# A change to a kernel

A Trainium2 kernel in Tile. Each change is traced through the code before it is run; then its result is given, and at the end why.

## The inputs

From the reference program:

~~~python
D_MODEL = 1024
BATCH = 1
SEQ = 256
DEPTH = 1
GRID_W = 64
CTX_LEN = 256
D_FOURIER = 512
F_GROUPS = 4
F_GROUP_DIM = D_FOURIER // F_GROUPS
D_RNN = 1024
RNN_HEADS = 8
RNN_BLOCK = D_RNN // RNN_HEADS
CONV_W = 4
CONV_LEFT = 2
LRU_C = 8.0
COL_R0 = D_FOURIER
COL_G0 = COL_R0 + D_RNN
COL_M0 = COL_G0 + D_RNN
D_IN = COL_M0 + 2 * D_MODEL
N_EXPERTS = 32
TOP_K = 4
D_EXPERT = 1024
SWIGLU_ALPHA = 1.702
SWIGLU_LIMIT = 7.0
MOE_BLOCK = 256
EPS = 1e-6
kernel_name = "hybrid_fnet_rglru_moe_dit_block"
_drawn_inputs = setup_inputs
def setup_inputs(seed: int = 0) -> dict:
    key = jax.random.key(seed)
    ks = jax.random.split(key, 32)
    f32 = jnp.float32
    nrm = lambda k, s, sc: jax.random.normal(k, s, f32) * sc
    u = jax.random.uniform(ks[16], (DEPTH, 2, D_RNN), f32, 0.9, 0.999)
    a0 = u ** (1.0 / LRU_C)
    lru_lambda = jnp.log(a0) - jnp.log1p(-a0)
    return {
        "x": nrm(ks[0], (BATCH, SEQ, D_MODEL), 1.0),
        "c": nrm(ks[1], (BATCH, D_MODEL), 1.0),
        "ctx": nrm(ks[2], (BATCH, CTX_LEN, D_MODEL), 1.0),
        "c_ctx": nrm(ks[3], (D_MODEL,), 1.0),
        "w_ada": nrm(ks[4], (DEPTH, D_MODEL, 6 * D_MODEL), 0.5 * D_MODEL ** -0.5),
        "b_ada": nrm(ks[5], (DEPTH, 6 * D_MODEL), 0.01),
        "norm1": 1.0 + nrm(ks[6], (DEPTH, D_MODEL), 0.02),
        "w_in": nrm(ks[7], (DEPTH, D_MODEL, D_IN), D_MODEL ** -0.5),
        "conv_w": nrm(ks[8], (DEPTH, CONV_W, D_RNN), CONV_W ** -0.5),
        "conv_b": nrm(ks[9], (DEPTH, D_RNN), 0.01),
        "gate_a_w": nrm(ks[10], (DEPTH, 2, RNN_HEADS, RNN_BLOCK, RNN_BLOCK), RNN_BLOCK ** -0.5),
        "gate_a_b": nrm(ks[11], (DEPTH, 2, D_RNN), 0.01),
        "gate_x_w": nrm(ks[12], (DEPTH, 2, RNN_HEADS, RNN_BLOCK, RNN_BLOCK), RNN_BLOCK ** -0.5),
        "gate_x_b": nrm(ks[13], (DEPTH, 2, D_RNN), 0.01),
        "lru_lambda": lru_lambda,
        "w_fourier": nrm(ks[14], (DEPTH, D_FOURIER, D_MODEL), D_FOURIER ** -0.5),
        "w_rnn": nrm(ks[15], (DEPTH, D_RNN, D_MODEL), D_RNN ** -0.5),
        "w_out": nrm(ks[17], (DEPTH, D_MODEL, D_MODEL), D_MODEL ** -0.5),
        "norm2": 1.0 + nrm(ks[18], (DEPTH, D_MODEL), 0.02),
        "w_router": nrm(ks[19], (DEPTH, D_MODEL, N_EXPERTS), D_MODEL ** -0.5),
        "b_router": nrm(ks[20], (DEPTH, N_EXPERTS), 0.01),
        "w_gu": nrm(ks[21], (DEPTH, N_EXPERTS, D_MODEL, 2 * D_EXPERT), D_MODEL ** -0.5),
        "b_gu": nrm(ks[22], (DEPTH, N_EXPERTS, 2 * D_EXPERT), 0.01),
        "w_down": nrm(ks[23], (DEPTH, N_EXPERTS, D_EXPERT, D_MODEL), D_EXPERT ** -0.5),
        "b_down": nrm(ks[24], (DEPTH, N_EXPERTS, D_MODEL), 0.01),
        "norm_f": 1.0 + nrm(ks[25], (D_MODEL,), 0.02),
    }
def setup_inputs(seed=0):
    import zlib
    import numpy as np
    out = dict(_drawn_inputs(seed))
    spreads = {}
    factors = {'norm1': 5.685,
     'conv_b': 3.313,
     'gate_a_b': 42.756,
     'gate_x_b': 33.135,
     'norm2': 13.02,
     'b_router': 31.158,
     'b_gu': 46.303,
     'b_down': 193.925,
     'norm_f': 22.294}
    for name, (base, spread) in spreads.items():
        noise = np.random.default_rng([zlib.crc32(name.encode()), seed]).standard_normal(out[name].shape)
        drawn = base * np.exp(spread * noise) if base else spread * noise
        out[name] = __import__('jax').numpy.asarray(drawn.astype(out[name].dtype))
    for name, factor in factors.items():
        out[name] = (out[name] * factor).astype(out[name].dtype)
    return out
~~~

## The kernel

This version passes the check below. Parts that the changes do not touch are left out, as marked.

~~~python
import math
from contextlib import ExitStack
import numpy as np
import concourse.bass as bass
import concourse.tile as tile
from concourse import mybir
from concourse._compat import with_exitstack
import concourse._compat as _compat
def _quiet(msg, *args, **kwargs):
    pass
_compat.warn_once_per_call_stack = _quiet
_compat.log.warn_once_per_call_stack = _quiet
F32 = mybir.dt.float32
F32R = mybir.dt.float32r
BF = mybir.dt.bfloat16
I32 = mybir.dt.int32
U32 = mybir.dt.uint32
AF = mybir.ActivationFunctionType
OP = mybir.AluOpType
AX = mybir.AxisListType
ET = mybir.EngineType
P = 128
T = 256
D = 1024
KD = D // P
DF = 512
NE = 32
TOPK = 4
FE = 1024
CAP = 64
MORE = 32
BOTH = CAP + MORE
EPS = 1e-6
ALPHA = 1.702
LIMIT = 7.0
SLOT = 2048
NSLOT = 19
NT2K = 8
CW = 256
LAST = NE
FIRST = 2
BIG = 3e38
LA = 4
WIDTH = 6
LAG = 0.5
ROOM = 1.7
SLACK = 0.5
SPARE = 2
ORDER = "g0 G0 a g1 a R1 M0 four0 a four1 G1 G2 g2 G3 a a a g3 R2 M1 a a M2 a g4 M3 M4 a g5 R3 a M5 M6 a a a g6 a g7 M7 f0 f1 f2 a r0 f3 r1 r2 r3 o0 o1 o2 o3"
KEEP = "777777775763354513242122"
BIAS = 8
HEAD = "ada0 R0 ada1 ada2 ada3 F0 ada4 F1 ada5 ada6 ada7"
STEPS = "p0 s0 l0 R0 p1 n0 s1 l1 p2 s2 l2 F0 p3 mR01 s3 mR02 l3 p4 mF02 F1 s4 mR03 mF03 l4 p5 mR04 s5 p6 mF14 l5 s6 p7 mF05 l6 mF15 s7 mR06 mF06 l7 mF07 mF17 mR07"
SPLIT = {"R0": "APVP", "F0": "VPVP", "F1": "APVP"}
WARM = 10
HEAD_END = 54.0
STEP = {"R": 5.1, "F": 2.6, "g": 2.6, "G": 2.6, "M": 2.6, "f": 2.6, "r": 2.6, "o": 2.6, "four": 2.6, "ada": 0.9}
def order_of(text):
    n = 0
    for w in text.split():
        if w == "a":
            yield "ada", n
            n += 1
        else:
            yield w.rstrip("0123456789"), int(w[-1])
S_C, S_CC, S_N1, S_N2, S_CW, S_CB, S_GA, S_GX, S_LAM, S_END = 0, 8, 16, 24, 32, 64, 72, 88, 104, 120
C_ID, C_UT, C_IO, C_END = 0, 128, 256, 512
B_CH, B_END = 512, 768
N_C = T // 2 + 1
@with_exitstack
def block_kernel(ctx: ExitStack, tc: tile.TileContext, x, cx, small, b_ada, w_ada0, w_ada, w_in, gate_w,
                 w_f, w_r, w_o, w_rt, b_rt, w_gu, b_gu, w_dn, b_dn, nf, c_a, c_b, out):
    nc = tc.nc
    V, S, G, PE = nc.vector, nc.scalar, nc.gpsimd, nc.tensor
    per = ctx.enter_context(tc.tile_pool(name="per", bufs=1))
    tmp = ctx.enter_context(tc.tile_pool(name="tmp", bufs=1))
    rng = ctx.enter_context(tc.tile_pool(name="rng", bufs=NSLOT))
    psp = ctx.enter_context(tc.tile_pool(name="psp", bufs=8, space=bass.MemoryType.PSUM))
    ctx.enter_context(tc.manual_schedule())
    def bank():
        return psp.tile([P, 512], F32, name="bank")
    def t2k(dt=F32):
        return tmp.tile([P, 512], dt, name="t2k", bufs=NT2K)
    def extra(name, shape=(P, 8 * 67)):
        return tmp.tile(list(shape), F32, name=name)
    def square_sum(src, acc):
        junk = tmp.tile([P, src.shape[-1]], BF, name="t2k", bufs=NT2K)
        S.activation(junk, src, AF.Square, accum_out=acc)
    now = [0.0]
    tf = {"A": 0.0, "V": 0.0, "P": 0.0, "D": 0.0}
    at = {}
    def book(e, cost, after=0.0):
        tf[e] = max(tf[e], now[0], after) + cost
        return tf[e]
    def least(after=0.0, **cost):
        return min(cost, key=lambda e: max(tf[e], now[0], after) + cost[e])
    free = [NSLOT]
    held = {}
    todo = []
    def slot(name, dt=F32):
        assert free[0] > 0, name
        free[0] -= 1
        t = rng.tile([P, SLOT], dt, name="slot")
        held[name] = t
        return t
    def drop(*names):
        for name in names:
            del held[name]
            free[0] += 1
    def load(name, src, a):
        t = slot(name)
        nc.sync.dma_start(out=t.rearrange("p (a f) -> p a f", a=a) if a > 1 else t, in_=src)
        at[name] = book("D", 2.92) + 2.0
    def pump(keep=0):
        while todo and free[0] > keep:
            load(*todo.pop(0))
    def get(name, a):
        while name not in held:
            load(*todo.pop(0))
        return held[name].rearrange("p (a f) -> p a f", a=a)
    w_of = {"R": (w_in, 2), "F": (w_in, 0), "G": (w_in, 6), "M": (w_in, 10), "r": (w_r, 0), "o": (w_o, 0)}
    seq = []
    for n, c in order_of(ORDER):
        seq.extend([((n, c), j) for j in range(1 if n in ("g", "four", "ada") else 2)])
    for w in HEAD.split():
        n, c = w.rstrip("0123456789"), int(w[-1])
        if n == "ada":
            todo.append((w, w_ada0[c], 1))
        else:
            todo.append((w, w_of[n][0][w_of[n][1] + c], 1))
    for it, j in seq:
        c = it[1]
# ... lines 133 to 149 left out
    ca = per.tile([P, C_END], F32, name="ca")
    nc.sync.dma_start(out=ca, in_=c_a)
    ident = ca[:, C_ID:C_ID + P]
    before = ca[:, C_UT:C_UT + P]
    iota1 = ca[:, C_IO:C_IO + T]
    xs = per.tile([P, 2, D], F32, name="xs")
# ... lines 156 to 160 left out
    b0 = t2k()[:2 * KD, :P]
# ... lines 162 to 164 left out
    def ada_bias(g):
        b4 = t2k()[:4]
        nc.sync.dma_start(out=b4, in_=b_ada[4 * g:4 * g + 4])
        return b4
    def hilo(hi, lo, src, n, after=0.0):
        ca, cv = 0.1 + 0.00083 * n, 0.1 + 0.00052 * n
        if least(after, A=ca, V=cv) == "A":
# ... lines 172 to 177 left out
        if least(t, V=cv, P=cp + LAG) == "V":
# ... lines 179 to 182 left out
    def mm3(p, l, r, start, stop):
        PE.matmul(p, lhsT=l[0], rhs=r[0], start=start, stop=False, skip_group_check=True)
        PE.matmul(p, lhsT=l[0], rhs=r[1], start=False, stop=False, skip_group_check=True)
        PE.matmul(p, lhsT=l[1], rhs=r[0], start=False, stop=stop, skip_group_check=True)
    pt = bank()
    PE.transpose(pt[:, :S_END], sm, ident[:S_END, :S_END])
    smT = per.tile([P, S_END], F32, name="smT")
    V.tensor_copy(smT, pt[:, :S_END])
    sg = tmp.tile([P, 16], F32, name="sg")
    S.activation(sg, smT[:, S_C:S_C + 16], AF.Sigmoid)
    sil = tmp.tile([P, KD, 32], F32, name="ct")
# ... lines 194 to 196 left out
    def rstd_of(ss, n):
        v = tmp.tile([P, 4, 4], F32, name="rs", bufs=3)[:, :, :n]
        V.tensor_scalar(v[:, 0], ss, 0.25 / D, 0.25 * EPS, op0=OP.mult, op1=OP.add)
        S.activation(v[:, 1], v[:, 0], AF.Sqrt)
        V.reciprocal(v[:, 2], v[:, 1])
        for t in range(n):
            V.scalar_tensor_tensor(v[:, 3, t:t + 1], v[:, 2, t:t + 1], v[:, 0, t:t + 1], v[:, 1, t:t + 1],
                                   op0=OP.mult, op1=OP.add)
        V.reciprocal(v[:, 3], v[:, 3])
        return v[:, 3]
    lam = smT[:, S_LAM:S_END]
    sp = per.tile([P, 2, 16], F32, name="sp")
    lw = tmp.tile([P, 4, 16], F32, name="lw")
# ... lines 210 to 228 left out
    ss = tmp.tile([P, 4], F32, name="ss", bufs=2)
# ... lines 230 to 235 left out
    rs = rstd_of(ss, 4)
    def normed(o):
        for t in range(2):
            S.activation(hx[:, t, o], xs[:, t, o], AF.Copy, scale=rs[:, t:t + 1])
        for t in range(2):
            V.tensor_scalar(hc[:, t, o], hc[:, t, o], rs[:, 2 + t:3 + t], None, op0=OP.mult)
    normed(slice(0, 2 * P))
    def ada_step(p, n, k):
        w = get(f"ada{n}", 4)
        for j in range(4):
            PE.matmul(p[32 * j:32 * j + 32], lhsT=sil[:, k, :], rhs=w[:, j], start=k == 0, stop=False,
                      skip_group_check=True)
        drop(f"ada{n}")
    def ada_end(p, b4, m):
        for j in range(4):
            PE.matmul(p[32 * j:32 * j + 32], lhsT=ident[0:4, j:j + 1].to_broadcast([4, 32]), rhs=b4,
                      start=False, stop=True, skip_group_check=True)
        S.activation(m, p, AF.Copy)
        return m
    def ada_cols(m):
        p = bank()
        for c in range(4):
            PE.transpose(p[:, c * P:(c + 1) * P], m[:, c * P:(c + 1) * P], ident)
        return p.rearrange("p (c v j r) -> p c v j r", c=4, v=2, j=2)
    def ada_row(m, j, dst, scale=1.0):
        p = bank()
        PE.matmul(p, lhsT=ident[:, 32 * j:32 * j + 1].to_broadcast([P, P]), rhs=m, start=True, stop=True)
        S.activation(dst, p, AF.Copy, scale=scale)
# ... lines 264 to 274 left out
        at[it, j] = hilo(t[:, 0], t[:, 1], raw, D, at.get(key, 0.0))
# ... lines 276 to 280 left out
    def hparts(k, i, o=0, n=T):
        return [h[:, k, o:o + n] for h in hT[i]]
    def pe_R(c, ks):
        if ks[0] == 0:
            bk_of["R", c] = [bank(), bank()]
        for k in ks:
            t = sp_of[("R", c), k // 4]
            for i in range(2):
                for a in range(2):
                    mm3(bk_of["R", c][i][:, a * T:(a + 1) * T], [t[:, s, k % 4, i * P:(i + 1) * P] for s in range(2)],
                        hparts(k, a), k == 0 and a == 0, k == KD - 1)
    def pe_w(it, j, acts):
        if j == 0:
            bk_of[it] = bank()
        t = sp_of[it, j]
        for k in range(4 * j, 4 * j + 4):
            for i in range(2):
                mm3(bk_of[it][:, i * T:(i + 1) * T], [t[:, s, k % 4, i * P:(i + 1) * P] for s in range(2)], acts(k),
                    k == 0 and i == 0, k == KD - 1)
    def pe_t(it, ks, acts):
        if ks[0] == 0:
            bk_of[it] = bank()
        for k in ks:
            t = sp_of[it, k // 4]
            for i in range(2):
                mm3(bk_of[it][:, i * T:(i + 1) * T], acts(k, i), [t[:, s, k % 4] for s in range(2)],
                    k == 0 and i == 0, k == KD - 1)
    def pe_f(it, j):
        if j == 0:
            bk_of[it] = bank()
        t = sp_of[it, 0]
        for g in range(4):
            mm3(bk_of[it][:, j * T:(j + 1) * T], [t[:, s, g, j * P:(j + 1) * P] for s in range(2)],
                [yTs[:, s, g] for s in range(2)], g == 0 and j == 0, g == 3)
    def two(p):
        return p.rearrange("p (a t) -> p a t", a=2)
    Z, U, A, L, GP, PG = {}, {}, {}, {}, {}, {}
    yl = None
    def tap(j, h):
        return smT[:, S_CW + j * KD + h:S_CW + j * KD + h + 1]
    def conv_z(c):
        ub = per.tile([P, 2, 512], F32, name="row")
# ... lines 323 to 334 left out
    def conv_u(h):
        e = V
        at["u", h] = book("V", 2.7, at["z", h])
        z, u = Z.pop(h), U[h]
        e.tensor_copy(z[:, 1:4, 0:2], z[:, 0:3, 64:66])
        e.tensor_copy(z[:, 0:3, 66:67], z[:, 1:4, 2:3])
        uu = u.rearrange("p (r l) -> p r l", r=8)
        e.tensor_scalar(uu, z[:, :, 0:64], tap(0, h), smT[:, S_CB + h:S_CB + h + 1], op0=OP.mult, op1=OP.add)
        for j in (1, 2, 3):
            e.scalar_tensor_tensor(uu, z[:, :, j:j + 64], tap(j, h), uu, op0=OP.mult, op1=OP.add)
    def gate_split(h):
        gw, us = [t2k(F32R), t2k(F32R)], [t2k(F32R), t2k(F32R)]
        key = f"gates{h // 4}"
        t = hilo(gw[0], gw[1], get(key, 4)[:, h % 4], 512, at[key])
        if h % 4 == 3:
            drop(key)
        at[("g", h), 0] = max(t, hilo(us[0], us[1], U[h], 512, at["u", h]))
        GP[h] = gw, us
    def pe_gates(h):
        gw, us = GP.pop(h)
        PG[h] = []
        for d in range(2):
            for i in range(2):
                p = bank()
                o = (2 * i + d) * P
                mm3(p, [g[:, o:o + P] for g in gw], us, True, True)
                PG[h].append(p)
    def lru_gates(h):
        if h % 2 == 0:
            L["a"] = slot(f"La{h}").rearrange("p (h d t) -> p h d t", h=2, d=2)
        A[h] = L["a"][:, h % 2]
        l = L[h] = slot(f"L{h}").rearrange("p (a d t) -> p a d t", a=2, d=2)
        for d in range(2):
            for i, s0 in ((0, S_GA), (1, S_GX)):
                c = s0 + d * KD + h
                S.activation(l[:, i, d], PG[h][2 * d + i], AF.Sigmoid, bias=smT[:, c:c + 1])
                t = book("A", 0.6)
            at["t", h] = book("P", 1.25, t)
            G.tensor_mul(l[:, 1, d], l[:, 1, d], U[h])
    def lru_decay(h):
        l = L[h]
        for d in range(2):
            c = d * KD + h
            S.activation(A[h][:, d], l[:, 0, d], AF.Exp, scale=sp[:, 1, c:c + 1])
            S.activation(l[:, 0, d], l[:, 0, d], AF.Tanh, scale=sp[:, 0, c:c + 1])
            at["d", h] = book("A", 1.25)
    def lru_sqrt(c):
        for h in (2 * c, 2 * c + 1):
            S.activation(L[h][:, 0], L[h][:, 0], AF.Sqrt)
            at["s", h] = book("A", 1.6)
    def lru_scan(h, d):
        l = L[h]
        V.scalar_tensor_tensor(l[:, 0, d], A[h][:, d], 1.0, l[:, 0, d], op0=OP.add, op1=OP.mult)
        V.tensor_mul(l[:, 0, d], l[:, 0, d], l[:, 1, d])
        a, b, y = A[h][:, d], l[:, 0, d], l[:, 1, d]
        if d == 0:
            V.tensor_tensor_scan(y, a, b, 0.0, op0=OP.mult, op1=OP.add)
        else:
            V.tensor_tensor_scan(y[:, T - 1::-1], a[:, T - 1::-1], b[:, T - 1::-1], 0.0, op0=OP.mult, op1=OP.add)
            V.tensor_tensor_scan(y[:, 2 * T - 1:T - 1:-1], a[:, 2 * T - 1:T - 1:-1], b[:, 2 * T - 1:T - 1:-1],
                                 y[:, 0:1], op0=OP.mult, op1=OP.add)
        at["sc", h, d] = book("V", 2.8)
    def lru_out(h):
        nonlocal yl
        l = L[h]
        if yl is None:
            yl = slot("yl").rearrange("p (k t) -> p k t", k=KD)
        e, n, cost = (V, "V", 0.4) if least(V=0.4, P=0.8) == "V" else (G, "P", 0.8)
        at["y", h] = book(n, cost, at["sc", h, 1])
        e.tensor_add(yl[:, h], l[:, 1, 0, T:], l[:, 1, 1, T:])
        drop(f"L{h}")
        if h % 2:
            drop(f"La{h - 1}")
# ... lines 408 to 443 left out
    def merge_slot(i):
        if i not in mg:
            mg[i] = slot(f"mg{i}").rearrange("p (k t) -> p k t", k=KD)
        return mg[i]
# ... lines 448 to 450 left out
    def add(level, needs, engines, f, *args):
        units.append((level, len(at) + len(units), needs, engines, f, args))
        units.sort(key=lambda u: u[0])
    def run_unit(force=False):
        for u in units:
            if all(k in at and (force or at[k] <= now[0] + SLACK) for k in u[2]) \
                    and (force or min(tf[e] for e in u[3]) < now[0] + ROOM):
                units.remove(u)
                u[4](*u[5])
                return True
        return False
    ada_p, ada_b = {}, {}
    g1b = None
    mod2 = per.tile([P, 2, KD], F32, name="mod2")
    wrt = tmp.tile([P, KD, NE], F32, name="gw")
    ss2 = tmp.tile([P, 2, 4], F32, name="ss2")
    pl = []
    def tokens(k, t):
        return hparts(k, 1, t * P, P)
    def x_half(k):
        return hparts(k, 1)
    def pre(it, j):
        n, c = it
        if n == "g":
            gate_split(c)
        elif n in w_of or n == "f":
            split_half(it, j)
    def mid(it, j):
# ... lines 479 to 483 left out
        elif n in "GM":
# ... lines 485 to 495 left out
        elif n == "ada":
# ... lines 497 to 501 left out
            if k == KD - 1:
                m = per.tile([P, 512], F32, name="m2") if g == 2 else t2k()
# ... lines 504 to 507 left out
        elif n in w_of:
            drop(f"{n}{c}s{j}")
    def ys_part(q):
        nonlocal ysp
        if not ysp:
            ysp = [slot(f"ys{s}", F32R).rearrange("p (k t) -> p k t", k=KD) for s in range(2)]
        o = slice(4 * q, 4 * q + 4)
        e, n, cost = (V, "V", 1.2) if least(V=1.2, P=2.3) == "V" else (G, "P", 2.3)
        e.tensor_mul(gl[:, o], gl[:, o], yl[:, o])
        at["ys", q] = hilo(ysp[0][:, o], ysp[1][:, o], gl[:, o], D, book(n, cost))
        if q:
            drop("gl", "yl")
# ... lines 520 to 605 left out
    ones = per.tile([P, P], F32, name="ones")
    V.memset(ones, 1.0)
    lb = per.tile([P, NE], F32, name="lb")
    bt = per.tile([3 * NE, 2 * FE], BF, name="bt")
    sel = per.tile([3 * NE, NE], BF, name="sel")
    brt = per.tile([1, NE], F32, name="brt")
    iota0 = per.tile([P, NE], F32, name="iota0")
    V.tensor_scalar(iota0, iota1[:, :NE], -1.0, None, op0=OP.add)
    def bias_load():
        raw = slot("bias")
        at["bias"] = book("D", 2.5) + 2.0
        for g in range(3):
            nc.sync.dma_start(out=raw[g * NE:(g + 1) * NE], in_=b_gu)
        V.tensor_add(sel, ident[:3 * NE, :NE], ident[:3 * NE, NE:2 * NE])
        V.tensor_add(sel, sel, ident[:3 * NE, 2 * NE:3 * NE])
# ... lines 621 to 633 left out
    def router_tables():
        p = bank()
        for k in range(KD):
            PE.matmul(p[:, :NE], lhsT=mod2[:, 0, k:k + 1].to_broadcast([P, P]), rhs=wrt[:, k, :],
                      start=k == 0, stop=False)
        PE.matmul(p[:, :NE], lhsT=ones[0:1, :], rhs=brt, start=False, stop=True)
        V.tensor_copy(lb, p[:, :NE])
        V.tensor_mul(wrt, wrt, mod2[:, 1].unsqueeze(2).to_broadcast([P, KD, NE]))
    def residual(c, p):
        s = slice(c * CW, (c + 1) * CW)
        q = t2k()
        for t in range(2):
            V.tensor_mul(q[:, t * T:(t + 1) * T], p[:, t], g1b[c // 2][:, (c % 2) * CW:(c % 2 + 1) * CW])
            V.tensor_add(xs[:, t, s], xs[:, t, s], q[:, t * T:(t + 1) * T])
            square_sum(xs[:, t, s], ss2[:, t, c:c + 1])
    lq = {}
    def logits_t(c, engines="V"):
        q = lq[c] = t2k()
        n = 2 * T // len(engines)
        pT = [bank()[:, :n] for _ in engines]
        for i in range(4):
            t, o = i // 2, i * P
            PE.transpose(pT[o // n][:, o % n:o % n + P], xs[:, t, (2 * c + i % 2) * P:(2 * c + i % 2 + 1) * P], ident)
        for i, e in enumerate(engines):
            if e == "A":
                S.activation(q[:, i * n:(i + 1) * n], pT[i], AF.Copy)
            else:
                V.tensor_copy(q[:, i * n:(i + 1) * n], pT[i])
    def logits(c):
        if not pl:
            pl.extend([bank(), bank()])
        q = lq.pop(c)
        for t in range(2):
            for i in range(2):
                k = 2 * c + i
                PE.matmul(pl[t][:, :NE], lhsT=q[:, (2 * t + i) * P:(2 * t + i + 1) * P], rhs=wrt[:, k, :],
                          start=k == 0, stop=k == KD - 1)
    def may_pre(it):
        return it[0] != "g" or at.get(("u", it[1]), 1e9) <= now[0] + 1.0
# ... lines 673 to 686 left out
    sel2 = tmp.tile([P, 2], F32, name="sel2")
    V.tensor_reduce(sel2, ident.rearrange("p (j r) -> p r j", j=4)[:, :2], op=OP.add, axis=AX.X)
    mod = per.tile([P, 2, 2, KD], F32, name="mod")
    def warm(n):
        p = bank()
        for _ in range(n):
            PE.matmul(p[:, :P], lhsT=ident, rhs=ident, start=True, stop=True)
    bc = tmp.tile([P, 2 * KD], F32, name="bc")
# ... lines 695 to 726 left out
    def low(c):
        v = hp.pop(c)
        for a in range(2):
            V.tensor_sub(hT[a][1][:, c], v[:, a * T:(a + 1) * T], hT[a][0][:, c])
# ... lines 731 to 736 left out
    def head_mm(it, c):
        ks = range(n_of[it], c + 1)
        n_of[it] = c + 1
        if it[0] == "R":
            pe_R(it[1], ks)
        else:
            pe_t(it, ks, tokens)
# ... lines 744 to 766 left out
                (V if b == "V" else G).tensor_sub(t[:, 1], raw[:, 4 * j:4 * j + 4], t[:, 0])
# ... lines 768 to 783 left out
    made = set()
    def prepare(n, force=False):
        for s in left[:n]:
            if s not in made and (force or may_pre(s[0]) and free[0] > SPARE):
                pre(*s)
                made.add(s)
    def ripe(s):
        return (s in made or s[0][0] in ("four", "ada")) and all(at.get(k, 1e9) <= now[0] + SLACK for k in needs(*s))
# ... lines 792 to 830 left out
    g2b = per.tile([P, D], F32, name="row")
# ... lines 832 to 838 left out
    lg = per.tile([P, 2, NE + TOPK], F32, name="lg")
    G.memset(lg[:, :, NE:], -BIG)
    v8 = per.tile([P, 2, 8], F32, name="v8")
    mr = per.tile([P, 2, NE + TOPK], F32, name="mr")
    msk = per.tile([P, 2, NE], F32, name="msk")
    wts = per.tile([P, 2, NE], F32, name="wts")
    pos = per.tile([P, 2, NE], F32, name="pos")
    ex = per.tile([P, 2, 4], F32, name="ex")
    sq = tmp.tile([P, 2], F32, name="sq")
    V.tensor_reduce(sq, ss2, op=OP.add, axis=AX.X)
# ... lines 849 to 855 left out
        V.max(out=v8[:, t], in_=lg[:, t, :NE])
    V.memset(v8[:, :, TOPK:], -BIG)
    for t in range(2):
        V.match_replace(out=mr[:, t], in_to_replace=v8[:, t], in_values=lg[:, t], imm_value=BIG)
    V.tensor_scalar(msk, mr[:, :, :NE], BIG, None, op0=OP.is_equal)
    PE.matmul(p[:, :NE], lhsT=before, rhs=msk[:, 0], start=True, stop=True)
    PE.matmul(p[:, NE:2 * NE], lhsT=before, rhs=msk[:, 1], start=True, stop=False)
    PE.matmul(p[:, NE:2 * NE], lhsT=ones, rhs=msk[:, 0], start=False, stop=True)
    for t in range(2):
        PE.matmul(pc[0:1, :NE], lhsT=ones[:, 0:1], rhs=msk[:, t], start=t == 0, stop=t == 1)
    V.scalar_tensor_tensor(pos, p[:, :2 * NE].rearrange("p (t e) -> p t e", t=2), 1.0, msk, op0=OP.add, op1=OP.mult)
    cnt = per.tile([1, NE], I32, name="cnt")
    def col(a, t, e):
        return a[:, t, e:e + 1] if e != "x" else cols[:, (2 if a is wts else 0) + t:(2 if a is wts else 0) + t + 1]
    def pick(e, s0, n):
        gm = tmp.tile([P, 2, BOTH], F32, name="gm", bufs=2)[:, :, :n]
        for t in range(2):
            V.tensor_scalar(gm[:, t], iota1[:, s0:s0 + n], col(pos, t, e), rs2[:, t:t + 1],
                            op0=OP.is_equal, op1=OP.mult)
        return gm
    def gather(gm, tiles):
        n = gm.shape[-1]
        ps = [bank(), bank()]
        xT = [t[:, k % 4 * n:(k % 4 + 1) * n] for t in tiles for k in range(4)]
        for k in range(KD):
            p = ps[k // 4][:, k % 4 * n:(k % 4 + 1) * n]
            for t in range(2):
                PE.matmul(p, lhsT=xs[:, t, k * P:(k + 1) * P], rhs=gm[:, t], start=t == 0, stop=t == 1)
        for k in range(KD):
            p = ps[k // 4][:, k % 4 * n:(k % 4 + 1) * n]
            if k % 2:
                S.activation(xT[k], p, AF.Identity, bias=mod2[:, 0, k:k + 1], scale=mod2[:, 1, k:k + 1])
            else:
                V.tensor_scalar(xT[k], p, mod2[:, 1, k:k + 1], mod2[:, 0, k:k + 1], op0=OP.mult, op1=OP.add)
        return xT
    def gate_banks(n):
        w = FE * n // P
        if n == 32:
            p = bank()
            return [p[:, :w], p[:, w:]]
        return [bank()[:, :w], bank()[:, :w]]
    def gate_up(e, ps, xT, n, ks):
        m = P // n
        w = FE // m
        for k in ks:
            wt = held[f"gu{e}.{k}"]
            for i, p in enumerate(ps):
                for j in range(m):
                    PE.matmul(p[j * n:(j + 1) * n], lhsT=xT[k], rhs=wt[:, i * FE + j * w:i * FE + (j + 1) * w],
                              start=k == 0 and (i == 0 or m == 2), stop=False, skip_group_check=True)
    def gate_bias(e, ps, n):
        one = sel[:, e:e + 1] if e != "x" else selx
        m = P // n
        w = FE // m
        for i, p in enumerate(ps):
            for j in range(m):
                PE.matmul(p[j * n:(j + 1) * n], lhsT=one.to_broadcast([3 * NE, n]),
                          rhs=bt[:, i * FE + j * w:i * FE + (j + 1) * w], start=False, stop=True,
                          skip_group_check=True)
    def swiglu(ps, g, s, u):
        w = ps[0].shape[-1]
        g, s, u = g[:, :w], s[:, :w], u[:, :w]
        V.tensor_scalar(g, ps[0], LIMIT, None, op0=OP.min)
        S.activation(s, g, AF.Sigmoid, scale=ALPHA)
        V.tensor_scalar(u, ps[1], LIMIT, -LIMIT, op0=OP.min, op1=OP.max)
        V.scalar_tensor_tensor(g, u, 1.0, g, op0=OP.add, op1=OP.mult)
        V.tensor_mul(g, g, s)
        return g
    def act_t(g, aT):
        w = g.shape[-1]
        p = bank()
        for c in range(w // P):
            PE.transpose(p[:, c * P:(c + 1) * P], g[:, c * P:(c + 1) * P], ident)
        V.tensor_copy(aT[:, :w], p[:, :w])
        return aT
    def down(e, aT, n):
        m = P // n
        w = D // m
        p = bank()
        for k in range(KD):
            wt = held[f"dn{e}.{k // 2}"]
            j, c = divmod(k, KD // m)
            o = c * P + j * n
            for h in range(m):
                PE.matmul(p[h * n:(h + 1) * n, :w], lhsT=aT[:, o:o + n],
                          rhs=wt[:, (k % 2) * D + h * w:(k % 2) * D + (h + 1) * w],
                          start=k == 0, stop=k == KD - 1, skip_group_check=True)
        return p[:, :w]
    def spread(gw, e, s0, n):
        for t in range(2):
            V.tensor_scalar(gw[t], iota1[:, s0:s0 + n], col(pos, t, e), col(wts, t, e),
                            op0=OP.is_equal, op1=OP.mult)
    def comb(gw, ct):
        p = bank()
        for t in range(2):
            PE.transpose(p[:gw.shape[-1], t * P:(t + 1) * P], gw[:, t], ident)
        V.tensor_copy(ct, p[:gw.shape[-1], :T])
        return ct
    def block_up(e, xT, g):
        n = xT[0].shape[-1]
        ps = gate_banks(n)
        gate_up(e, ps, xT, n, range(KD))
        gate_bias(e, ps, n)
        if n == CAP:
            return swiglu(ps, g, extra("b2")[:, :512], extra("b3")[:, :512])
        b = extra("b0")
        return swiglu(ps, g, b[:, :256], b[:, 256:512])
    def row_of(e):
        return CAP + MORE * (e - LAST + 3) if LAST - 3 <= e < LAST - 1 else e % 4 * MORE
    def more_down(e, g, aT):
        p = bank()
        for c in range(2):
            PE.transpose(p[:, c * P:(c + 1) * P], g[:, c * P:(c + 1) * P], ident)
        V.tensor_copy(aT, p[:, :256])
        p = down(e, aT, MORE)
        o = row_of(e)
        for j in range(4):
            V.tensor_mul(yx[j // 2][o:o + MORE, j % 2 * 256:(j % 2 + 1) * 256], p[j * MORE:(j + 1) * MORE],
                         g2b[j * MORE:(j + 1) * MORE, j * 256:(j + 1) * 256])
    def more_add(ct):
        for t in range(2):
            for j in range(2):
                PE.matmul(acc[t][j], lhsT=ct[:, t * P:(t + 1) * P], rhs=yx[j], start=False, stop=False,
                          skip_group_check=True)
    def block_down(e, s0, n, g):
        m = P // n
        w = D // m
        b = [extra(f"b{i}")[:, :512] for i in (0, 2, 3)]
        gwx = tmp.tile([P, 2, P], F32, name="gwx")[:, :, :n]
        ct = tmp.tile([P, T], F32, name="ctx")[:n]
        spread([gwx[:, t] for t in range(2)], e, s0, n)
        aT = act_t(g, b[0])
        comb(gwx, ct)
        p = down(e, aT, n)
        for j in range(m):
            h, o = divmod(j * w, 512)
            V.tensor_mul(b[1 + h][:n, o:o + w], p[j * n:(j + 1) * n], g2b[j * n:(j + 1) * n, j * w:(j + 1) * w])
        for t in range(2):
            for h in range(2):
                PE.matmul(acc[t][h], lhsT=ct[:, t * P:(t + 1) * P], rhs=b[1 + h][:n], start=False, stop=False,
                          skip_group_check=True)
    gm = pick(0, 0, CAP)
    V.tensor_copy(cnt, pc[0:1, :NE])
    xT = gather(gm, [t2k(), t2k()])
    for t in range(2):
        V.tensor_scalar(ex[:, t, 0:1], v8[:, t, 0:1], -1.0, None, op0=OP.mult)
        S.activation(wts[:, t], lg[:, t, :NE], AF.Exp, bias=ex[:, t, 0:1])
        V.scalar_tensor_tensor(wts[:, t], wts[:, t], 1.0, msk[:, t], op0=OP.mult, op1=OP.mult, accum_out=ex[:, t, 1:2])
        V.reciprocal(ex[:, t, 2:3], ex[:, t, 1:2])
        V.tensor_scalar(wts[:, t], wts[:, t], ex[:, t, 2:3], None, op0=OP.mult)
    acc = [[bank() for _ in range(2)] for _ in range(2)]
    bd = slot("bd")[:NE, :D]
    nc.sync.dma_start(out=bd, in_=b_dn)
    def add_start():
        wT = t2k()
        V.tensor_mul(bd, bd, g2b[:NE])
        p = bank()
        for t in range(2):
            PE.transpose(p[:NE, t * P:(t + 1) * P], wts[:, t], ident)
        V.tensor_copy(wT[:NE, :T], p[:NE, :T])
        for t in range(2):
            for j in range(2):
                s = slice(j * 512, (j + 1) * 512)
                PE.matmul(acc[t][j], lhsT=wT[:NE, t * P:(t + 1) * P], rhs=bd[:, s], start=False, stop=False,
                          skip_group_check=True)
                PE.matmul(acc[t][j], lhsT=ident, rhs=xs[:, t, s], start=False, stop=False, skip_group_check=True)
        drop("bd")
    _, counts = nc.values_load_multi_w_load_instructions(
        cnt, engines=[ET.PE, ET.Activation, ET.DVE],
        skip_runtime_bounds_check_because="a count of tokens, from 0 to 256 by construction")
    base = per.tile([P, NE], F32, name="base")
    posx = per.tile([P, 2, NE], F32, name="posx")
    more = per.tile([1, NE + 1], I32, name="more")
    lw2 = tmp.tile([NE, 4], F32, name="lw2")
    def leftover():
        p = bank()
        for t in range(2):
            PE.matmul(p[:NE, 0:1], lhsT=msk[:, t], rhs=ones[:, 0:1], start=t == 0, stop=t == 1)
        V.memset(base, float(BOTH))
        V.memset(base[:, :FIRST], float(CAP))
        PE.transpose(p[:NE, 1:2], base[0:1], ident[0:1, 0:1])
        V.tensor_copy(lw2[:, 3:4], p[:NE, 1:2])
        V.tensor_tensor(lw2[:, 0:1], p[:NE, 0:1], lw2[:, 3:4], op=OP.is_gt)
        for t in range(2):
            V.tensor_sub(posx[:, t], pos[:, t], base)
        p = bank()
        PE.matmul(p[:NE, 0:1], lhsT=before[:NE, :NE], rhs=lw2[:, 0:1], start=True, stop=True)
        PE.matmul(p[:NE, 1:2], lhsT=before[:NE, :NE], rhs=ones[:NE, 0:1], start=True, stop=True)
        V.tensor_copy(lw2[:, 1:3], p[:NE, 0:2])
        s2 = tmp.tile([NE, NE], F32, name="s2")
        V.tensor_scalar(s2, iota0[:NE], lw2[:, 1:2], lw2[:, 0:1], op0=OP.is_equal, op1=OP.mult)
        p = bank()
        PE.matmul(p[0:1, :NE], lhsT=lw2[:, 2:3], rhs=s2, start=True, stop=True)
        PE.matmul(p[0:1, NE:NE + 1], lhsT=lw2[:, 0:1], rhs=ones[:NE, 0:1], start=True, stop=True)
        V.tensor_copy(more, p[0:1, :NE + 1])
    cols = selx = nfb = None
    def last_slots():
        nonlocal cols, selx, nfb
        nfb = slot("nfb")[:, :D]
        nc.sync.dma_start(out=nfb, in_=bass.AP(tensor=nf.tensor, offset=nf.offset, ap=[[0, P], [1, D]]))
        n_more = nc.values_load(more[0:1, NE:NE + 1], min_val=0, max_val=NE,
                                skip_runtime_bounds_check_because="a count of experts by construction")
        with tc.If(n_more > 0):
            with tc.For_i(0, n_more) as i:
                e = nc.values_load(more[0:1, bass.ds(i, 1)], min_val=0, max_val=NE - 1,
                                   skip_runtime_bounds_check_because="the index of an expert by construction")
                for k in range(KD):
                    t = held[f"gux.{k}"] = rng.tile([P, SLOT], F32, name="slot")
                    nc.sync.dma_start(out=t, in_=w_gu[bass.ds(e * D + k * P, P), :])
                for k in range(KD // 2):
                    t = held[f"dnx.{k}"] = rng.tile([P, SLOT], F32, name="slot")
                    nc.sync.dma_start(out=t.rearrange("p (a f) -> p a f", a=2),
                                      in_=w_dn[bass.ds(e * FE + 2 * k * P, 2 * P), :].rearrange("(a p) f -> p a f", p=P))
                cols = tmp.tile([P, 4], F32, name="cols")
                for t in range(2):
                    V.tensor_copy(cols[:, t:t + 1], posx[:, t, bass.ds(e, 1)])
                    V.tensor_copy(cols[:, 2 + t:3 + t], wts[:, t, bass.ds(e, 1)])
                work = rng.tile([P, SLOT], F32, name="slot")
                selx = tmp.tile([3 * NE, 1], BF, name="selx")
                V.tensor_copy(selx, sel[:, bass.ds(e, 1)])
                for s0, n in ((0, CAP), (CAP, CAP), (2 * CAP, CAP)):
                    b0 = extra("b0")
                    x = gather(pick("x", s0, n), [b0[:, :256], b0[:, 256:512]])
                    block_down("x", s0, n, block_up("x", x, work[:, :512]))
    def add_pair(e, ct):
        for t in range(2):
            for j in range(2):
                PE.matmul(acc[t][j], lhsT=ct[:, t * P:(t + 1) * P], rhs=yp[j], start=e == 1, stop=False,
                          skip_group_check=True)
    yx = [extra(n)[:, :512] for n in ("b2", "b3")]
    for y in yx:
        G.memset(y, 0.0)
    gwx = tmp.tile([P, 2, P], F32, name="gwx")
    G.memset(gwx, 0.0)
    for e in range(LAST):
        pump()
        while f"gu{e}.{KD - 1}" not in held:
            load(*todo.pop(0))
        i = e % 2
        if i == 0 or e == LAST - 1:
            gw = tmp.tile([P, 2, P], F32, name="gw")
        if e == LAST - 1:
            g2h = t2k()
            for j in range(2):
                r = slice(j * CAP, (j + 1) * CAP)
                G.tensor_copy(g2h[r], g2b[r, j * 512:(j + 1) * 512])
        if e + 1 < LAST:
            gm = pick(e + 1, 0, BOTH)
        if e < LAST - 2:
            spread([gw[:, t, i * CAP:(i + 1) * CAP] for t in range(2)], e, 0, CAP)
        elif e == LAST - 1:
            for h in range(2):
                spread([gw[:, t, h * CAP:(h + 1) * CAP] for t in range(2)], e, 0, CAP)
        four = e > FIRST and e % 4 == 1 or e == LAST - 1
        if four:
            ctx4 = comb(gwx, tmp.tile([P, T], F32, name="ctx"))
        ps = gate_banks(CAP)
        for k in range(KD):
            gate_up(e, ps, [q[:, :CAP] for q in xT], CAP, [k])
            if e < FIRST:
                drop(f"gu{e}.{k}")
                pump()
        gate_bias(e, ps, CAP)
        if e == LAST - 1:
            more_add(ctx4)
        g = swiglu(ps, t2k(), t2k(), t2k())
        xN = xT
        if e + 1 < LAST:
            xN = gather(gm, [t2k(), t2k()])
        if e >= FIRST:
            b1 = extra("b1")
            gx = b1[:, :256]
            with tc.If(counts[e] > CAP):
                block_up(e, [q[:, CAP:] for q in xT], gx)
            for k in range(KD):
                drop(f"gu{e}.{k}")
        xT = xN
        pump()
        while f"dn{e}.{KD // 2 - 1}" not in held:
            load(*todo.pop(0))
        if e == 3:
            leftover()
        if e == 5:
            add_start()
        aT = act_t(g, t2k())
        if e and i == 0:
            add_pair(e - 1, ct)
        if four and e < LAST - 1:
            more_add(ctx4)
        if e >= FIRST:
            o = row_of(e)
            if four:
                gwx = tmp.tile([P, 2, P], F32, name="gwx")
                if e == LAST - 1:
                    G.memset(gwx, 0.0)
            spread([gwx[:, t, o:o + MORE] for t in range(2)], e, CAP, MORE)
            if e == LAST - 2:
                spread([gwx[:, t, :CAP] for t in range(2)], e, 0, CAP)
        if i:
            ct = comb(gw, tmp.tile([P, T], F32, name="ct"))
        elif e < LAST - 2:
            yp = [t2k(), t2k()]
        p = down(e, aT, CAP)
        if e == LAST - 1:
            yl = t2k()
            V.tensor_mul(yl, p, g2h)
        else:
            y = yp if e < LAST - 2 else yx
            for j in range(2):
                r = slice(j * CAP, (j + 1) * CAP)
                V.tensor_mul(y[j][i * CAP:(i + 1) * CAP], p[r], g2b[r, j * 512:(j + 1) * 512])
        if e >= FIRST:
            with tc.If(counts[e] > CAP):
                more_down(e, gx, b1[:, 256:512])
                if e == LAST - 1:
                    more_add(comb(gwx, tmp.tile([P, T], F32, name="ctx")))
        for k in range(KD // 2):
            drop(f"dn{e}.{k}")
    last_slots()
    for t in range(2):
        for j in range(2):
            h = slice(j * CAP, (j + 1) * CAP)
            PE.matmul(acc[t][j], lhsT=ct[h, t * P:(t + 1) * P], rhs=yl[h], start=False, stop=True,
                      skip_group_check=True)
    ss3 = tmp.tile([P, 4], F32, name="ss", bufs=2)
    S.activation(ss2[:, 0, 0:1], ss2[:, 0, 0:1], AF.Sqrt)
    parts = [(t, j, slice(j * 512, (j + 1) * 512)) for t in range(2) for j in range(2)]
    for t, j, s in parts:
        square_sum(acc[t][j], ss3[:, 2 * t + j:2 * t + j + 1])
        if (t, j) != (1, 1):
            V.tensor_mul(xs[:, t, s], acc[t][j], nfb[:, s])
    s2 = tmp.tile([P, 2], F32, name="sq")
    V.tensor_reduce(s2, ss3.rearrange("p (t j) -> p t j", t=2), op=OP.add, axis=AX.X)
    rs3 = rstd_of(s2, 2)
    for t, j, s in parts:
        r = rs3[:, t:t + 1]
        if (t, j) == (1, 1):
            V.scalar_tensor_tensor(xs[:, t, s], acc[t][j], r, nfb[:, s], op0=OP.mult, op1=OP.mult)
        elif j == 0:
            S.activation(xs[:, t, s], xs[:, t, s], AF.Copy, scale=r)
        else:
            V.tensor_scalar(xs[:, t, s], xs[:, t, s], r, None, op0=OP.mult)
        nc.sync.dma_start(out=out[t * P:(t + 1) * P, s], in_=xs[:, t, s])
# ... lines 1199 to 1211 left out
def _tiles(w, c):
    k, n = w.shape[0] // P, w.shape[1] // c
    return w.reshape(k, P, n, c).transpose(2, 1, 0, 3).reshape(n, P, k * c)
def _layout(inputs):
# ... lines 1216 to 1220 left out
    r = {
        "x": a["x"].reshape(T, D),
        "ctx": a["ctx"].reshape(T, D),
        "small": np.concatenate(rows, 0),
        "b_ada": a["b_ada"].reshape(12, 512),
# ... lines 1226 to 1243 left out
def kernel(**inputs):
    import concourse.bacc as _bacc
    from concourse.bass_utils import run_bass_kernel_spmd as _run
    arrays = {f"in_{k}": v for k, v in _layout(inputs).items()}
    nc = _bacc.Bacc("TRN2", target_bir_lowering=False, num_devices=1)
    args = [nc.dram_tensor(k, v.shape, mybir.dt.from_np(v.dtype), kind="ExternalInput").ap()
            for k, v in arrays.items()]
    args.append(nc.dram_tensor("out_0", (T, D), F32, kind="ExternalOutput").ap())
    with tile.TileContext(nc) as tc:
        block_kernel(tc, *args)
    r = _run(nc, [arrays], core_ids=[0])
    return r.results[0]["out_0"].reshape(1, T, D)
~~~

## The check

Each version is built for the chip and then run in the instruction-level simulator with its race detector on. The run must end, and the outputs must be finite and agree with the reference within bounds. A version can fail by a data race, a semaphore race, a deadlock, NaN or inf, wrong values, a read of memory that it has not written, or a refusal by the build. The simulator fills memory that was never written with NaN and refuses most reads of bytes that still belong to an earlier tile. Tile gives a tile its slot at its first write; tiles of one tag take their slots in the order in which the code first writes them, while other ready work may be reordered; a deadlock over slots is found when the kernel is built. The race detector takes semaphore waits and drains, with what follows from them, as order. Queue order serves between TensorE's matmuls and transposes, except in the row-tile case below; on another engine it does not order a compute instruction's write after an earlier compute instruction's read, whatever the distance. It also counts as data races, when nothing orders them, two engines on one PSUM bank and 32-partition quadrant, reads included; two matmuls from different row tiles of one tiling mode into one bank and quadrant; and two Pool instructions in which different Q7 cores both read or both write the same 16 partitions, the cores being counted from each operand's start partition. A wait on an engine's compute instruction covers its earlier compute instructions. Most reads of SBUF or PSUM bytes last written under another tensor's name are refused, padding included.

## Change 1, to the kernel above

~~~diff
--- before.py
+++ after.py
@@ -28,8 +28,8 @@
 TOPK = 4
 FE = 1024
 CAP = 64
-MORE = 32
-BOTH = CAP + MORE
+SUB = 32
+BOTH = 3 * SUB
 EPS = 1e-6
 ALPHA = 1.702
 LIMIT = 7.0
@@ -960,23 +960,10 @@
             return swiglu(ps, g, extra("b2")[:, :512], extra("b3")[:, :512])
         b = extra("b0")
         return swiglu(ps, g, b[:, :256], b[:, 256:512])
-    def row_of(e):
-        return CAP + MORE * (e - LAST + 3) if LAST - 3 <= e < LAST - 1 else e % 4 * MORE
-    def more_down(e, g, aT):
-        p = bank()
-        for c in range(2):
-            PE.transpose(p[:, c * P:(c + 1) * P], g[:, c * P:(c + 1) * P], ident)
-        V.tensor_copy(aT, p[:, :256])
-        p = down(e, aT, MORE)
-        o = row_of(e)
+    def rows_of(p, y, o):
         for j in range(4):
-            V.tensor_mul(yx[j // 2][o:o + MORE, j % 2 * 256:(j % 2 + 1) * 256], p[j * MORE:(j + 1) * MORE],
-                         g2b[j * MORE:(j + 1) * MORE, j * 256:(j + 1) * 256])
-    def more_add(ct):
-        for t in range(2):
-            for j in range(2):
-                PE.matmul(acc[t][j], lhsT=ct[:, t * P:(t + 1) * P], rhs=yx[j], start=False, stop=False,
-                          skip_group_check=True)
+            V.tensor_mul(y[j // 2][o:o + SUB, j % 2 * 256:(j % 2 + 1) * 256], p[j * SUB:(j + 1) * SUB],
+                         g2b[j * SUB:(j + 1) * SUB, j * 256:(j + 1) * 256])
     def block_down(e, s0, n, g):
         m = P // n
         w = D // m
@@ -1077,11 +1064,30 @@
                     b0 = extra("b0")
                     x = gather(pick("x", s0, n), [b0[:, :256], b0[:, 256:512]])
                     block_down("x", s0, n, block_up("x", x, work[:, :512]))
-    def add_pair(e, ct):
+    def add_rows(ct, y, start=False, stop=False):
         for t in range(2):
             for j in range(2):
-                PE.matmul(acc[t][j], lhsT=ct[:, t * P:(t + 1) * P], rhs=yp[j], start=e == 1, stop=False,
+                PE.matmul(acc[t][j], lhsT=ct[:, t * P:(t + 1) * P], rhs=y[j], start=start, stop=stop,
                           skip_group_check=True)
+    def block_third(e, g, aT):
+        b = extra("b0")
+        gw3 = b[:, :256].rearrange("p (t c) -> p t c", t=2)
+        ct3 = b[:, 256:512]
+        for t in range(2):
+            V.tensor_scalar(gw3[:, t].rearrange("p (h c) -> p h c", h=4),
+                            iota1[:, 2 * SUB:3 * SUB].unsqueeze(1).to_broadcast([P, 4, SUB]), col(pos, t, e),
+                            col(wts, t, e), op0=OP.is_equal, op1=OP.mult)
+        p = act_t(g, aT)
+        comb(gw3, ct3)
+        p = down(e, aT, SUB)
+        for h in range(4):
+            r = slice(h * SUB, (h + 1) * SUB)
+            V.tensor_mul(g[r], p[r], g2b[r, h * 256:(h + 1) * 256])
+        for t in range(2):
+            for h in (0, 2, 1, 3):
+                r = slice(h * SUB, (h + 1) * SUB)
+                PE.matmul(acc[t][h // 2][:, h % 2 * 256:(h % 2 + 1) * 256], lhsT=ct3[r, t * P:(t + 1) * P],
+                          rhs=g[r], start=False, stop=False, skip_group_check=True)
     yx = [extra(n)[:, :512] for n in ("b2", "b3")]
     for y in yx:
         G.memset(y, 0.0)
@@ -1091,44 +1097,61 @@
         pump()
         while f"gu{e}.{KD - 1}" not in held:
             load(*todo.pop(0))
-        i = e % 2
-        if i == 0 or e == LAST - 1:
-            gw = tmp.tile([P, 2, P], F32, name="gw")
-        if e == LAST - 1:
-            g2h = t2k()
+        if e + 1 < LAST:
+            gm = pick(e + 1, 0, BOTH)
+        if e < FIRST:
+            if e == 0:
+                gw = tmp.tile([P, 2, P], F32, name="gw")
+            spread([gw[:, t, e * CAP:(e + 1) * CAP] for t in range(2)], e, 0, CAP)
+            ps = gate_banks(CAP)
+            for k in range(KD):
+                gate_up(e, ps, [q[:, :CAP] for q in xT], CAP, [k])
+                drop(f"gu{e}.{k}")
+                pump()
+            gate_bias(e, ps, CAP)
+            g = swiglu(ps, t2k(), t2k(), t2k())
+            xT = gather(gm, [t2k(), t2k()])
+            pump()
+            while f"dn{e}.{KD // 2 - 1}" not in held:
+                load(*todo.pop(0))
+            aT = act_t(g, t2k())
+            if e == 0:
+                yp = [t2k(), t2k()]
+            else:
+                ct = comb(gw, tmp.tile([P, T], F32, name="ct"))
+            p = down(e, aT, CAP)
             for j in range(2):
                 r = slice(j * CAP, (j + 1) * CAP)
-                G.tensor_copy(g2h[r], g2b[r, j * 512:(j + 1) * 512])
-        if e + 1 < LAST:
-            gm = pick(e + 1, 0, BOTH)
-        if e < LAST - 2:
-            spread([gw[:, t, i * CAP:(i + 1) * CAP] for t in range(2)], e, 0, CAP)
-        elif e == LAST - 1:
-            for h in range(2):
-                spread([gw[:, t, h * CAP:(h + 1) * CAP] for t in range(2)], e, 0, CAP)
-        four = e > FIRST and e % 4 == 1 or e == LAST - 1
-        if four:
-            ctx4 = comb(gwx, tmp.tile([P, T], F32, name="ctx"))
-        ps = gate_banks(CAP)
-        for k in range(KD):
-            gate_up(e, ps, [q[:, :CAP] for q in xT], CAP, [k])
-            if e < FIRST:
-                drop(f"gu{e}.{k}")
-                pump()
-        gate_bias(e, ps, CAP)
-        if e == LAST - 1:
-            more_add(ctx4)
-        g = swiglu(ps, t2k(), t2k(), t2k())
+                V.tensor_mul(yp[j][e * CAP:(e + 1) * CAP], p[r], g2b[r, j * 512:(j + 1) * 512])
+            for k in range(KD // 2):
+                drop(f"dn{e}.{k}")
+            continue
+        i, final = (e - FIRST) % 4, e >= LAST - 2
+        if i == 0:
+            gw = tmp.tile([P, 2, P], F32, name="gw")
+            if e > FIRST:
+                gwx = tmp.tile([P, 2, P], F32, name="gwx")
+        spread([gw[:, t, i * SUB:(i + 1) * SUB] for t in range(2)], e, 0, SUB)
+        if final:
+            spread([gw[:, t, (i + 2) * SUB:(i + 3) * SUB] for t in range(2)], e, SUB, SUB)
+        else:
+            spread([gwx[:, t, i * SUB:(i + 1) * SUB] for t in range(2)], e, SUB, SUB)
+        ps = gate_banks(SUB)
+        gate_up(e, ps, [q[:, :SUB] for q in xT], SUB, range(KD))
+        gate_bias(e, ps, SUB)
+        q, r = t2k(), t2k()
+        g = swiglu(ps, q[:, :256], r[:, :256], r[:, 256:])
+        aT = q[:, 256:]
         xN = xT
         if e + 1 < LAST:
             xN = gather(gm, [t2k(), t2k()])
-        if e >= FIRST:
-            b1 = extra("b1")
-            gx = b1[:, :256]
-            with tc.If(counts[e] > CAP):
-                block_up(e, [q[:, CAP:] for q in xT], gx)
-            for k in range(KD):
-                drop(f"gu{e}.{k}")
+        b1, b4 = extra("b1"), per.tile([P, 512], F32, name="m2")
+        with tc.If(counts[e] > SUB):
+            block_up(e, [q[:, SUB:2 * SUB] for q in xT], b1[:, :256])
+            with tc.If(counts[e] > 2 * SUB):
+                block_up(e, [q[:, 2 * SUB:] for q in xT], b4[:, :256])
+        for k in range(KD):
+            drop(f"gu{e}.{k}")
         xT = xN
         pump()
         while f"dn{e}.{KD // 2 - 1}" not in held:
@@ -1137,46 +1160,26 @@
             leftover()
         if e == 5:
             add_start()
-        aT = act_t(g, t2k())
-        if e and i == 0:
-            add_pair(e - 1, ct)
-        if four and e < LAST - 1:
-            more_add(ctx4)
-        if e >= FIRST:
-            o = row_of(e)
-            if four:
-                gwx = tmp.tile([P, 2, P], F32, name="gwx")
-                if e == LAST - 1:
-                    G.memset(gwx, 0.0)
-            spread([gwx[:, t, o:o + MORE] for t in range(2)], e, CAP, MORE)
-            if e == LAST - 2:
-                spread([gwx[:, t, :CAP] for t in range(2)], e, 0, CAP)
-        if i:
+        act_t(g, aT)
+        if i == 0:
+            add_rows(ct, yp, start=e == FIRST)
+            if e > FIRST:
+                add_rows(ctx4, yx)
+            yp = yx if final else [t2k(), t2k()]
+        if i == 3 or e == LAST - 1:
             ct = comb(gw, tmp.tile([P, T], F32, name="ct"))
-        elif e < LAST - 2:
-            yp = [t2k(), t2k()]
-        p = down(e, aT, CAP)
-        if e == LAST - 1:
-            yl = t2k()
-            V.tensor_mul(yl, p, g2h)
-        else:
-            y = yp if e < LAST - 2 else yx
-            for j in range(2):
-                r = slice(j * CAP, (j + 1) * CAP)
-                V.tensor_mul(y[j][i * CAP:(i + 1) * CAP], p[r], g2b[r, j * 512:(j + 1) * 512])
-        if e >= FIRST:
-            with tc.If(counts[e] > CAP):
-                more_down(e, gx, b1[:, 256:512])
-                if e == LAST - 1:
-                    more_add(comb(gwx, tmp.tile([P, T], F32, name="ctx")))
+            if i == 3:
+                ctx4 = comb(gwx, tmp.tile([P, T], F32, name="ctx"))
+        rows_of(down(e, aT, SUB), yp, i * SUB)
+        with tc.If(counts[e] > SUB):
+            aT = act_t(b1[:, :256], b1[:, 256:512])
+            rows_of(down(e, aT, SUB), yx, (i + 2 if final else i) * SUB)
+            with tc.If(counts[e] > 2 * SUB):
+                block_third(e, b4[:, :256], b4[:, 256:])
         for k in range(KD // 2):
             drop(f"dn{e}.{k}")
+    add_rows(ct, yx, stop=True)
     last_slots()
-    for t in range(2):
-        for j in range(2):
-            h = slice(j * CAP, (j + 1) * CAP)
-            PE.matmul(acc[t][j], lhsT=ct[h, t * P:(t + 1) * P], rhs=yl[h], start=False, stop=True,
-                      skip_group_check=True)
     ss3 = tmp.tile([P, 4], F32, name="ss", bufs=2)
     S.activation(ss2[:, 0, 0:1], ss2[:, 0, 0:1], AF.Sqrt)
     parts = [(t, j, slice(j * 512, (j + 1) * 512)) for t in range(2) for j in range(2)]
~~~

### Trace

1. Hunks.
- H1: `MORE` becomes `SUB = 32`; `BOTH = 3 * SUB` = 96, the same value as 64 + 32.
- H2: `row_of`, `more_down` and `more_add` go. `rows_of(p, y, o)` holds the four VectorE multiplies from PSUM into `y`.
- H3: `add_pair` becomes `add_rows`. New `block_third` uses tag b0 (`gw3`, `ct3`), banks for `act_t`, `comb` and `down`, and eight K=32 matmuls into `acc`.
- H4: experts 0 and 1 get their own branch with n = 64. Experts 2..31 run blocks of 32 in groups of four (`i = (e - 2) % 4`), with nested Ifs. `b4` uses tag m2; tags gw, gwx, t2k and b1 are touched.
- H5: new `add_rows` calls, `ct` and `ctx4`, second and third down blocks. `add_rows(ct, yx, stop=True)` moves in front of `last_slots()`; the closing matmuls with `yl` go.

2. Coverage of positions. `pos` is 1-based and `iota1[:, s0:s0+n]` selects positions s0+1..s0+n. For e >= 2 the blocks cover 1..32, 33..64 and 65..96; `base` is 96 there and 64 for e < 2. `leftover` still takes over exactly where the blocks end.

3. `xT` shapes. At e = 0, `gm = pick(1, 0, BOTH)` gives n = 96, so `xT` spans 4 × 96 = 384 columns of a 512 tile. The slices `[:SUB]`, `[SUB:2*SUB]` and `[2*SUB:]` are 32 wide each.

4. Unconditional gate block with n = 32. `gate_banks(32)` gives one bank with halves of w = 256. In `gate_up`, `start=k == 0 and (i == 0 or m == 2)` with m = 4 sets start for i = 0 only, once per quadrant j. The i = 1 half uses disjoint columns and finds its bits clear, which the Trainium skill, PSUM — Partial Sum Buffer, gives as a working idiom. In `swiglu` only VectorE reads `ps`. `g = q[:, :256]` and `aT = q[:, 256:]` are disjoint, and `act_t` writes `aT[:, :256]` before `down` reads columns up to 128 + 96 + 32 = 256.

5. Accumulation flags on `acc`. At e = 2, i = 0: `add_rows(ct, yp, start=True)` with `ct` and `yp` from e = 0, 1, both 64-row halves written. Does any earlier matmul touch `acc`? `block_third(2)` comes later in the same trip and `add_start` at e = 5. After `stop=True`, `last_slots` may add with `start=False`; the last flag leaves the bits set, so the sum continues. A builder check on that order is not printed.

6. Group bookkeeping. For e = 2..5, `gw` columns 0..127 and `gwx` columns 0..127 are all spread, and `ct`, `ctx4` are made at e = 5. At e = 6 both are added, before the If of e = 6 rewrites `yx` rows 0..31. A skipped If leaves finite old rows in `yx` (first the memset zeros), against zero weights because no token has position 33..64. At e = 30 (i = 0, final): `gw` columns 0..31 and 64..95, e = 31: 32..63 and 96..127; `yx` rows match through `i * SUB` and `(i + 2) * SUB`. `yx` is assigned to `yp` only after `add_rows(ctx4, yx)`. At e = 30 `gwx` is allocated and never written; it takes no slot without a write.

7. Tag t2k, 8 slots. Per trip: `q`, `r`, two for `xN`, and two for `yp` when i = 0. At e = 6, i = 0, on writing `xN`: old `yp` (2), `xT` (2, read in the If), `q`, `xN` (2) = 7. The new `yp` is first written in `rows_of`, after `r`, `xT` and old `yp` have had their last reads. At e = 5, `wT` comes after `r` and `xT` are finished: 2 + 1 + 2 + 1 = 6. The count does not exceed 8.

8. PSUM banks: `acc` holds 4 of 8. Gate 1 plus gather 2 makes 3; inside the Ifs, one gate bank each; `block_third` takes three banks, each drained before or soon after the next. There is room.

9. `b4`, tag m2, `bufs=1`, same shape as the earlier tile. Columns 0..255 are written in the first nested If and read in the second under the same condition `counts[e] > 2 * SUB`; 256..511 are written by `act_t` first. The last reader of the earlier m2 tile lies in lines left out. `b1` follows the same pattern with `> SUB`. Tag b0 is written whole in both halves before each read.

10. Tags b2, b3: `last_slots` reallocates them while `yx` lives there. The last read of `yx`, `add_rows(ct, yx, stop=True)`, now stands before `last_slots()`, so the slots are released in time.

11. The matmuls of `block_third`. `lhsT=ct3[r, ...]` and `rhs=g[r]` start at partition 32h with K = 32, so h = 0, 1, 2, 3 are four row tiles. The output is all 128 partitions of `acc[t][h // 2]`, columns `h % 2 * 256` onward. Sequence for t = 0:
- h = 0: row tile 0, bank `acc[0][0]`, columns 0..255
- h = 2: row tile 64, bank `acc[0][1]`, columns 0..255
- h = 1: row tile 32, bank `acc[0][0]`, columns 256..511
- h = 3: row tile 96, bank `acc[0][1]`, columns 256..511

Do h = 0 and h = 1 share bank and quadrant? Yes, all four quadrants of one bank, from row tiles 0 and 32 of the same tiling mode. The removed closing matmuls used two row tiles also, but `acc[t][j]` gave each its own bank.

12. Is there an order between h = 0 and h = 1? The order (0, 2, 1, 3) only puts one matmul between them. The Trainium skill, TensorE: Matmul & The Clock Gate, states that matmuls in distinct row groups run concurrently, starting a few ns apart, so that distance separates nothing. The columns are disjoint, so no data dependency links the two. A wait on a VectorE multiply for `g[r]` says nothing of the completion of matmul h = 0, and no drain or wait on TensorE is written. The check counts this pair as a data race, queue order not serving across row tiles.

13. Is the block reached? 256 × 4 = 1024 assignments over 32 experts give a mean of 32; the block needs more than 64 at some e >= 2. `b_router` has a spread of 0.01 × 31 ≈ 0.31, and the shift `mod2[:, 0]` adds a logit offset per expert common to all tokens, while `norm2` is scaled by 13, which enlarges the token-dependent part. The passing kernel has `tc.If(counts[e] > CAP)` and a leftover path beyond 96, which points to skewed counts but does not prove them. Among 30 experts one count above 64 is likely, not certain.

14. Weighing. Steps 2 to 10 close on the printed lines. The broadcast input of the `tensor_scalar` for `gw3` is an SBUF read with partitions from dim 0. The one fault found is the row-tile pair in one `acc` bank, certain whenever any expert from 2 on has more than 64 tokens. If none has, the version should pass. The forecast is a data race at the h = 0 and h = 1 matmuls of `block_third`.

Verdict before the run: it fails with a data race (chance of passing: 25 in 100).

### Result

The version failed with a data race.

~~~text
PsumBankConflict: PSUM bank conflict (core 0): PE WRITE(bank_3125) and the earlier PE WRITE(bank_3125) both use PSUM bank 1, partitions 0-31, and nothing orders them: the earlier instruction is PE instruction #5396 and engine PE is only synchronized with PE instructions through #5395. PSUM collision: two Tensor Engine matmuls from different row tiles (stationary operands at SBUF partitions 0 and 32, tiling mode 32x128) write the same PSUM bank quadrant (partitions 0-127 and 0-127) without ordering. The PE array runs different row tiles of one tiling mode concurrently; on trn2 this is NRT error 1004 (PSUM_COLLISION) at 4 or more fp32 columns per matmul and silently wrong sums at 1-2 columns.
Prior Instruction I-11527 :  PE Matmult wait:S[DVE_49]>=1111 out=[dt.float32@bank_3125_set:[[512, 128], [1, 256]]] in=[dt.float32@m2_11218_set:[[512, 32], [1, 256]], dt.float32@b0_11479_set+256:[[536, 32], [1, 128]]] start_tensor_calc=False stop_tensor_calc=False tile_size=(32, 128) tile_position=(0, 0) 
Current Instruction I-11529 :  PE Matmult out=[dt.float32@bank_3125_set+256:[[512, 128], [1, 256]]] in=[dt.float32@m2_11218_set+16384:[[512, 32], [1, 256]], dt.float32@b0_11479_set+17408:[[536, 32], [1, 128]]] start_tensor_calc=False stop_tensor_calc=False tile_size=(32, 128) tile_position=(32, 0) 
~~~

## Trying a fix

Steps 11 and 12 found it: in `block_third`, I-11527 (`h = 0`, position (0, 0)) and I-11529 (`h = 1`, position (32, 0)) write `bank_3125` without order, as SBUF partitions 0 and 32 in mode 32x128. All products must start at partition 0; moving rows there needs no added wait.

~~~diff
--- before.py
+++ after.py
@@ -1070,5 +1070,5 @@
                 PE.matmul(acc[t][j], lhsT=ct[:, t * P:(t + 1) * P], rhs=y[j], start=start, stop=stop,
                           skip_group_check=True)
-    def block_third(e, g, aT):
+    def block_third(e, b4, b1):
         b = extra("b0")
         gw3 = b[:, :256].rearrange("p (t c) -> p t c", t=2)
@@ -1078,15 +1078,12 @@
                             iota1[:, 2 * SUB:3 * SUB].unsqueeze(1).to_broadcast([P, 4, SUB]), col(pos, t, e),
                             col(wts, t, e), op0=OP.is_equal, op1=OP.mult)
-        p = act_t(g, aT)
+        aT = act_t(b4[:, :256], b4[:, 256:])
         comb(gw3, ct3)
-        p = down(e, aT, SUB)
-        for h in range(4):
-            r = slice(h * SUB, (h + 1) * SUB)
-            V.tensor_mul(g[r], p[r], g2b[r, h * 256:(h + 1) * 256])
-        for t in range(2):
-            for h in (0, 2, 1, 3):
-                r = slice(h * SUB, (h + 1) * SUB)
-                PE.matmul(acc[t][h // 2][:, h % 2 * 256:(h % 2 + 1) * 256], lhsT=ct3[r, t * P:(t + 1) * P],
-                          rhs=g[r], start=False, stop=False, skip_group_check=True)
+        y = [b4, b1]
+        rows_of(down(e, aT, SUB), y, 0)
+        for t in range(2):
+            for j in range(2):
+                PE.matmul(acc[t][j], lhsT=ct3[:SUB, t * P:(t + 1) * P], rhs=y[j][:SUB, :512],
+                          start=False, stop=False, skip_group_check=True)
     yx = [extra(n)[:, :512] for n in ("b2", "b3")]
     for y in yx:
@@ -1176,5 +1173,5 @@
             rows_of(down(e, aT, SUB), yx, (i + 2 if final else i) * SUB)
             with tc.If(counts[e] > 2 * SUB):
-                block_third(e, b4[:, :256], b4[:, 256:])
+                block_third(e, b4, b1)
         for k in range(KD // 2):
             drop(f"dn{e}.{k}")
~~~

All four products of `block_third` now use row tile 0, and each fills one whole `acc` bank. `rows_of` writes 512 columns of rows 0..31 in both `b4` and `b1`, after `act_t` and `down` have read their old contents, so no tile is added. The new risk is the longer life of `b1`, which Tile orders. A fault hidden behind the first, in the nested Ifs or the final group, remains possible but none shows on the printed lines. Chance of passing: 84 in 100.

The patched version passed the check.

The pass confirms that the row-tile pair was the fault and that the patched version has no other fault that the check sees. The pair `h = 2` and `h = 3` (row tiles 64 and 96, both in `acc[t][1]`) had the same fault, and the patch removes it too. The patched version was not run on a chip. The patch cures it: only row tile 0 feeds `acc` in `block_third`. Given up is the chance for different row tiles to overlap, and three of the four copies in `ct3` are now unused. "All products must start at partition 0" is too strong: two row tiles with a bank each would do.

## Why change 1 failed

The deciding rule, stated in the message, is that matmuls from different row tiles of one tiling mode may not write one bank quadrant unordered; Tile gives two TensorE writes to one bank queue order only. The Trainium skill, PSUM — Partial Sum Buffer, states the same and reports error 1004 at 4 or more fp32 columns per matmul, so with 256 columns a trn2 chip would be harmed too (not run). Before the change, `more_add` read all 128 rows of `yx[j]`.

The trace in hindsight. Steps 11 and 12 decided it and hold. The result settles step 13, which rested on a guess about counts: both matmuls were reached, so some expert from 2 on has more than 64 tokens. Step 9 rested on left-out lines; its doubt about tag m2, step 5's doubt about `stop=True` before `last_slots()` and the slot count of step 7 are settled for the check, since the patched version keeps those lines and passed. Step 14 says that steps 2 to 10 close on the printed lines; that is too strong, since steps 5 and 9 each leave a point to something not printed. The trace named no second fault, and none showed.

To carry over. Where a change feeds matmuls from operand slices that start at different partitions with fewer than 128 rows, list the row tile and the PSUM bank of each matmul. Two row tiles of one tiling mode in one bank and quadrant need a real order; disjoint columns or one matmul in between do not give it.
